# A change to a kernel

A Trainium2 kernel in Tile. Each change is traced through the code before it is run; then its result is given, and at the end why.

## The inputs

From the reference program:

~~~python
D_MODEL = 1024
BATCH = 1
SEQ = 1024
DEPTH = 1
CHUNK = 64
N_META = 16
DN_HEADS = 8
DN_DK = 128
DN_DV = 256
DN_CONV = 4
DN_QK = DN_HEADS * DN_DK
DN_V = DN_HEADS * DN_DV
SB_HEADS = 8
SB_DH = 128
SB_W = SB_HEADS * SB_DH
SB_BLOCK = 128
D_FF = -(-8 * D_MODEL // (3 * 256)) * 256
PROJ_WIDTH = 2 * DN_QK + 2 * DN_V + 2 * DN_HEADS + 3 * SB_W + 2 * D_MODEL
RMS_EPS = 1e-6
L2_EPS = 1e-6
kernel_name = 'hybrid_gdn_stickbreak_block'
_drawn_inputs = setup_inputs
def setup_inputs(seed: int = 0) -> dict:
    key = jax.random.key(seed)
    ks = jax.random.split(key, 20)
    f32 = jnp.float32
    def nrm(k, shape, fan_in):
        return jax.random.normal(k, shape, f32) * (fan_in ** -0.5)
    def gain(k, n):
        return 1.0 + 0.02 * jax.random.normal(k, (DEPTH, n), f32)
    dt = jnp.exp(jax.random.uniform(ks[7], (DEPTH, DN_HEADS), f32) * (math.log(0.1) - math.log(1e-3)) + math.log(1e-3))
    return {
        'x': jax.random.normal(ks[0], (BATCH, SEQ, D_MODEL), f32),
        'meta_tokens': jax.random.normal(ks[1], (N_META, D_MODEL), f32),
        'norm_mix_gain': gain(ks[2], D_MODEL),
        'w_in': nrm(ks[3], (DEPTH, D_MODEL, PROJ_WIDTH), D_MODEL),
        'conv_q': nrm(ks[4], (DEPTH, DN_CONV, DN_QK), DN_CONV),
        'conv_k': nrm(ks[5], (DEPTH, DN_CONV, DN_QK), DN_CONV),
        'conv_v': nrm(ks[6], (DEPTH, DN_CONV, DN_V), DN_CONV),
        'dn_a_log': jnp.log(jax.random.uniform(ks[8], (DEPTH, DN_HEADS), f32, 1.0, 16.0)),
        'dn_dt_bias': dt + jnp.log(-jnp.expm1(-dt)),
        'dn_out_norm_gain': gain(ks[9], DN_DV),
        'sb_q_norm_gain': gain(ks[10], SB_DH),
        'sb_k_norm_gain': gain(ks[11], SB_DH),
        'w_branch_dn': nrm(ks[12], (DEPTH, DN_V, D_MODEL), DN_V),
        'w_branch_sb': nrm(ks[13], (DEPTH, SB_W, D_MODEL), SB_W),
        'w_out': nrm(ks[14], (DEPTH, D_MODEL, D_MODEL), D_MODEL),
        'norm_ffn_gain': gain(ks[15], D_MODEL),
        'w_ffn_in': nrm(ks[16], (DEPTH, D_MODEL, 2 * D_FF), D_MODEL),
        'w_ffn_out': nrm(ks[17], (DEPTH, D_FF, D_MODEL), D_FF),
    }
def setup_inputs(seed=0):
    import zlib
    import numpy as np
    out = dict(_drawn_inputs(seed))
    spreads = {}
    factors = {'norm_mix_gain': 3.92,
     'dn_out_norm_gain': 8.0,
     'sb_q_norm_gain': 24.999,
     'sb_k_norm_gain': 25.452,
     'norm_ffn_gain': 12.824}
    for name, (base, spread) in spreads.items():
        noise = np.random.default_rng([zlib.crc32(name.encode()), seed]).standard_normal(out[name].shape)
        drawn = base * np.exp(spread * noise) if base else spread * noise
        out[name] = __import__('jax').numpy.asarray(drawn.astype(out[name].dtype))
    for name, factor in factors.items():
        out[name] = (out[name] * factor).astype(out[name].dtype)
    return out
~~~

## The kernel

This version passes the check below. Parts that the changes do not touch are left out, as marked.

~~~python
from contextlib import ExitStack
import numpy as np
import concourse.bass as bass
import concourse.tile as tile
from concourse import mybir
from concourse.masks import make_identity
F32 = mybir.dt.float32
R32 = mybir.dt.float32r
AF = mybir.ActivationFunctionType
ALU = mybir.AluOpType
AX = mybir.AxisListType
P = 128
D = 1024
KT = D // P
S = 1024
NM = 16
T = S + NM
NC = S // P
H = 8
DFF = 2816
NF = DFF // P
EPS = 1e-6
NK0 = 2
HSC = float(128 ** -0.5)
CONV_CHUNKS = ((0, 348), (344, 350), (690, 350))
FULL_CHUNKS = ((0, 348), (348, 346), (694, 346))
REAL_CHUNKS = ((NM, 512), (NM + 512, 512))
PIECES = ((0, 400), (400, 384), (784, 256))
def bc(ap, shape):
    return ap.broadcast_to(shape)
def build(tc, ctx, hT, w_mix, w_ab, w_bd, w_bs, w_o, w_fi, w_fo, small, adt, outT):
    nc = tc.nc
    PS = bass.MemoryType.PSUM
    DR = bass.MemoryType.DRAM
    cp = ctx.enter_context(tc.tile_pool(name="cp", bufs=1))
    wp = ctx.enter_context(tc.tile_pool(name="wp", bufs=2))
    slab = ctx.enter_context(tc.tile_pool(name="slab", bufs=16))
    dram = ctx.enter_context(tc.tile_pool(name="dram", bufs=1, space=DR))
    dramr = ctx.enter_context(tc.tile_pool(name="dramr", bufs=3, space=DR))
    psp = ctx.enter_context(tc.tile_pool(name="psp", bufs=3, space=PS))
    def pool(name, bufs, side=None):
        st = ExitStack()
        return st.enter_context(tc.tile_pool(name=name, bufs=bufs, side=side, reuse_waits="tile")), st
    def pj():
        return psp.tile([P, 512], F32, tag="pj", name="pj", bufs=3)
    def ptr():
        return psp.tile([P, 512], F32, tag="ptr", name="ptr", bufs=2)
    def pch():
        return psp.tile([P, 512], F32, tag="pch", name="pch", bufs=2)
    def pout():
        return psp.tile([P, 512], F32, tag="pout", name="pout", bufs=1)
    ident = cp.tile([P, P], F32, name="ident")
    make_identity(nc, ident)
    ones = cp.tile([P, P], F32, name="ones")
    nc.gpsimd.memset(ones, 1.0)
    nhalf = cp.tile([P, 32], F32, name="nhalf")
    nc.gpsimd.memset(nhalf, -0.5)
    def pow_nhalf(out, in_):
        n = in_.shape[-1]
        nc.gpsimd.tensor_tensor(out, in_, nhalf[: in_.shape[0], :n], op=ALU.pow)
    sm = cp.tile([P, 148], F32, name="sm")
# ... lines 62 to 64 left out
    sbqg = sm[:, 130:131]
    sbkg = sm[:, 131:132]
    gmix = sm[:, 132:140]
    gffn = sm[:, 140:148]
    ad = cp.tile([P, 16], F32, name="ad")
    nc.sync.dma_start(ad, adt.partition_broadcast(P))
    def load_w(src, into=None):
        wr = wp.tile([P, KT, P], F32, name="wr")
        nc.sync.dma_start(wr, src.rearrange("p (k c) -> p k c", c=P))
        if into is None:
            wh = wp.tile([P, KT, P], R32, name="wh")
            wl = wp.tile([P, KT, P], R32, name="wl")
        else:
            wh, wl = (into.tile([P, S], R32, tag="s", name=n).rearrange("p (k c) -> p k c", c=P) for n in ("oh", "ol"))
        nc.scalar.copy(wh, wr)
        nc.vector.tensor_tensor(wl, wr, wh.bitcast(F32), op=ALU.subtract)
        return wh, wl
    def mm3(ps, pairs):
        n = 3 * len(pairs)
        i = 0
        for (ah, al, bh, bl) in pairs:
            for (u, v) in ((ah, bh), (ah, bl), (al, bh)):
                nc.tensor.matmul(ps, u, v, start=(i == 0), stop=(i == n - 1))
                i += 1
    def projs(tiles, src, chunks):
        xh, xl = src
        for ci, (s, n) in enumerate(chunks):
            for (wh, wl), evac, m in tiles:
                ps = pj()
                mm3(ps[:m, :n], [(wh[:, k, :m], wl[:, k, :m], xh[k][:, s:s + n], xl[k][:, s:s + n])
                                 for k in range(KT)])
                evac(ci, ps[:m, :n], s, n)
    def proj(w, src, chunks, evac):
        projs([(w, evac, P)], src, chunks)
    rows_d = dram.tile([3, 9, H, P], F32, name="rows_d")
    odn_d = dram.tile([2 * H, P, S], F32, name="odn_d")
    osb_d = dram.tile([H, P, S], F32, name="osb_d")
    zs_d = dram.tile([2 * H, P, S], F32, name="zs_d")
    kt_d = dram.tile([H, P, T], F32, name="kt_d")
    kd_d = dram.tile([H, P, NC, P], F32, name="kd_d")
    tt_d = dram.tile([H, P, S], F32, name="tt_d")
    da_d = dram.tile([H, P, S], F32, name="da_d")
    gate_d = dram.tile([2 * KT, P, S], F32, name="gate_d")
    xh = [slab.tile([P, T], R32, tag="s", name=f"xh{k}") for k in range(KT)]
    xl = [slab.tile([P, T], R32, tag="s", name=f"xl{k}") for k in range(KT)]
    xn = (xh, xl)
    hxs = []
    p0ctx = ExitStack()
    p0 = p0ctx.enter_context(tc.tile_pool(name="p0", bufs=1))
    for pi, (s, n) in enumerate(PIECES):
        hx = p0.tile([P, KT, n], F32, name=f"hx{pi}")
        for k0 in (0, 4):
            nc.sync.dma_start(hx[:, k0:k0 + 4, :], hT[:, k0:k0 + 4, s:s + n])
        hxs.append(hx)
        if pi == 0:
            war = cp.tile([P, KT, 16], F32, name="war")
            nc.sync.dma_start(war, w_ab.rearrange("p (k c) -> p k c", c=16))
            wah = cp.tile([P, KT, 16], R32, name="wah")
            nc.scalar.copy(wah, war)
            wal = cp.tile([P, KT, 16], R32, name="wal")
            nc.vector.tensor_tensor(wal, war, wah.bitcast(F32), op=ALU.subtract)
            wk0 = [load_w(w_mix[8 + h]) for h in range(NK0)]
    def sums(pi):
        s, n = PIECES[pi]
        hx = hxs[pi]
        offs = [0] if pi == 0 else []
        o = NM if pi == 0 else 0
        while o < n:
            offs.append(o)
            o += P
        nj = len(offs)
        sq = p0.tile([P, KT, 400], F32, name="sq")
        for k in range(KT):
            if k % 2 == 0:
                nc.scalar.activation(sq[:, k, :n], hx[:, k], AF.Square)
            else:
                nc.vector.tensor_tensor(sq[:, k, :n], hx[:, k], hx[:, k], op=ALU.mult)
        for w in (4, 2, 1):
            nc.vector.tensor_tensor(sq[:, 0:w, :n], sq[:, 0:w, :n], sq[:, w:2 * w, :n], op=ALU.add)
        pss = ptr()
        for j, o in enumerate(offs):
            nc.tensor.matmul(pss[:, j:j + 1], sq[:, 0, o:o + P], ones[:, 0:1], start=True, stop=True)
        rr = p0.tile([P, 4], F32, name="rr", bufs=2)
        nc.vector.tensor_scalar(out=rr[:, :nj], in0=pss[:, :nj], scalar1=1.0 / D, scalar2=EPS,
                                op0=ALU.mult, op1=ALU.add)
        pow_nhalf(rr[:, :nj], rr[:, :nj])
        prow = ptr()
        for j, o in enumerate(offs):
            w = NM if pi == 0 and j == 0 else P
            nc.tensor.matmul(prow[:, o:o + w], bc(rr[:w, j:j + 1], (w, P)), ident[:w, :w], start=True, stop=True)
        return prow
    def norm(pi, prow):
        s, n = PIECES[pi]
        hx = hxs[pi]
        for k in range(KT):
            nc.vector.scalar_tensor_tensor(hx[:, k], hx[:, k], gmix[:, k:k + 1], prow[:, :n],
                                           op0=ALU.mult, op1=ALU.mult)
            nc.scalar.copy(xh[k][:, s:s + n], hx[:, k])
            (nc.gpsimd if k % 3 == 0 else nc.vector).tensor_tensor(
                xl[k][:, s:s + n], hx[:, k], xh[k][:, s:s + n].bitcast(F32), op=ALU.subtract)
    prow = [sums(0), sums(1)]
    norm(0, prow[0])
    prow.append(sums(2))
    norm(1, prow[1])
    norm(2, prow[2])
    p0ctx.close()
    gp, gp_st = pool("gp", 2)
    sml, sml_st = pool("sml", 1)
    bias = sml.tile([P, 9, H, 2], F32, name="bias")
    beta = sml.tile([P, 9, H], F32, name="beta")
    nbe = sml.tile([P, 9, H], F32, name="nbe")
    ekd = sml.tile([P, 9, H], F32, name="ekd")
    egl = sml.tile([P, 9, H], F32, name="egl")
    ttm = sml.tile([NM, H, NM], F32, name="ttm")
    dtm = sml.tile([NM, H, NM], F32, name="dtm")
    dnc, dnc_st = pool("dnc", 1)
    p1, p1_st = pool("p1", 1)
    ap_, ap_st = pool("pa", 2, "right")
    def chain(*gens):
        for g in gens:
            yield from g
    def merge(*gens):
        gens = list(gens)
        while gens:
            for g in list(gens):
                if next(g, merge) is merge:
                    gens.remove(g)
    blk = dnc.tile([P, 8], F32, name="blk")
# ... lines 193 to 196 left out
    id16 = dnc.tile([P, 16], F32, name="id16")
    nc.vector.tensor_reduce(out=id16, in_=ident.rearrange("p (b i) -> p i b", i=16), axis=AX.X, op=ALU.add)
    blk2 = dnc.tile([P, 2], F32, name="blk2")
    nc.vector.tensor_reduce(out=blk2, in_=blk.rearrange("p (k two) -> p two k", two=2), axis=AX.X, op=ALU.add)
    m16 = dnc.tile([P, 32], F32, name="m16")
    nc.gpsimd.memset(m16, 0.0)
    nc.gpsimd.tensor_copy(m16[:, 0:16], bc(blk2[:, 1:2], (P, 16)))
    gi = iter(range(2 * KT))
    def gates(n):
        for _ in range(n):
            j = next(gi)
            spill_tile(72 + j, gate_d[j], False)
            yield
    def spill_tile(m, dst, silu):
        w = load_w(w_mix[m])
        def ev(ci, ps, s, n):
            gt = gp.tile([P, 512], F32, name="gt")
            nc.scalar.activation(gt, ps, AF.Sigmoid)
            if silu:
                nc.vector.tensor_tensor(gt, gt, ps, op=ALU.mult)
            nc.sync.dma_start(dst[:, ci * 512:(ci + 1) * 512], gt)
        proj(w, xn, REAL_CHUNKS, ev)
    def conv_evac(y, m):
        def ev(ci, ps, s, n):
            o = s if ci == 0 else s + 4
            e = s + n
            nc.scalar.activation(y[:, o:e], ps[:, o - s:n], AF.Copy, scale=cw[:, m, 3:4])
            for j in (2, 1, 0):
                sh = 3 - j
                oo = max(o, sh)
                nc.vector.scalar_tensor_tensor(y[:, oo:e], ps[:, oo - s - sh:n - sh], cw[:, m, j:j + 1],
                                               y[:, oo:e], op0=ALU.mult, op1=ALU.add)
            sg = gp.tile([P, 512], F32, tag="gt", name="sg")
            nc.scalar.activation(sg[:, :e - o], y[:, o:e], AF.Sigmoid)
            nc.vector.tensor_tensor(y[:, o:e], y[:, o:e], sg[:, :e - o], op=ALU.mult)
        return ev
    def conv_tile(y, m):
        proj(load_w(w_mix[m]), xn, CONV_CHUNKS, conv_evac(y, m))
    def tokview(t):
        return t.rearrange("p (n t) -> p n t", t=P)
    full = p1.tile([P, P], F32, name="full")
    nc.gpsimd.affine_select(out=full, in_=ones, pattern=[[1, P]], compare_op=ALU.is_ge,
                            fill=0.0, base=0, channel_multiplier=-1)
    suf = p1.tile([P, P], F32, name="suf")
    nc.gpsimd.affine_select(out=suf, in_=ones, pattern=[[-1, P]], compare_op=ALU.is_gt,
                            fill=0.0, base=0, channel_multiplier=1)
    loc = p1.tile([P, P], F32, name="loc")
    nc.gpsimd.tensor_copy(loc, full)
    nc.gpsimd.memset(loc[0:64, 64:128], 0.0)
    b2m = p1.tile([P, P], F32, name="b2m")
    nc.gpsimd.memset(b2m, 0.0)
    nc.gpsimd.tensor_copy(b2m[0:64, 0:64], suf[0:64, 0:64])
    nc.gpsimd.tensor_scalar(out=b2m[64:128, 64:128], in0=full[64:128, 64:128], scalar1=-1.0, scalar2=None,
                            op0=ALU.mult)
    abT = p1.tile([16, T], F32, name="abT")
    def ev_ab(ci, ps, s, n):
        nc.scalar.copy(abT[:, s:s + n], ps)
    yk0 = [ap_.tile([P, T], F32, name="yk", bufs=4) for h in range(NK0)]
    projs([((wah, wal), ev_ab, 16)] + [(wk0[h], conv_evac(yk0[h], 8 + h), P) for h in range(NK0)],
          xn, CONV_CHUNKS)
    pab = ptr()
# ... lines 258 to 260 left out
    ab = p1.tile([P, 9, 16], F32, name="ab")
# ... lines 262 to 265 left out
    a = p1.tile([P, 9, H], F32, name="a")
    nc.vector.tensor_tensor(a, ab[:, :, 0:8], bc(ad[:, 8:16].unsqueeze(1), sh), op=ALU.add)
    nab = p1.tile([P, 9, H], F32, name="nab")
    nc.vector.scalar_tensor_tensor(nab, a, -1.0, a, op0=ALU.mult, op1=ALU.min)
    e = p1.tile([P, 9, H], F32, name="e")
    nc.scalar.activation(e, nab, AF.Exp)
    u = p1.tile([P, 9, H], F32, name="u")
    nc.vector.tensor_scalar(out=u, in0=e, scalar1=2.0, scalar2=None, op0=ALU.add)
    nc.vector.reciprocal(u, u)
    nc.vector.tensor_tensor(u, u, e, op=ALU.mult)
    u2 = p1.tile([P, 9, H], F32, name="u2")
    nc.vector.tensor_tensor(u2, u, u, op=ALU.mult)
    lnu = p1.tile([P, 9, H], F32, name="lnu")
# ... lines 279 to 284 left out
    na = p1.tile([P, 8], F32, name="na")
    nc.scalar.activation(na, ad[:, 0:8], AF.Exp)
    nc.vector.tensor_scalar(out=na, in0=na, scalar1=-1.0, scalar2=None, op0=ALU.mult)
    g = p1.tile([P, 9, H], F32, name="g")
# ... lines 289 to 296 left out
    def pgv(j):
        return pg[:, j * 72:(j + 1) * 72].rearrange("p (n h) -> p n h", h=H)
    gl = p1.tile([P, 72], F32, name="gl")
# ... lines 300 to 302 left out
    eg = p1.tile([P, 9, H], F32, name="eg")
# ... lines 304 to 310 left out
    rws = p1.tile([72, 3, P], F32, name="rws")
    nc.scalar.copy(rws, prw[:72, 0:384].rearrange("p (a b) -> p a b", b=P))
    nc.sync.dma_start(rows_d.rearrange("a n h t -> (n h) a t"), rws)
    growm = p1.tile([NM, H, NM], F32, name="growm")
    nc.sync.dma_start(growm, rows_d[0, 8, :, 0:NM].partition_broadcast(NM))
    browm = p1.tile([NM, H, NM], F32, name="browm")
# ... lines 317 to 325 left out
    def keys_a(h):
        if h < NK0:
            yk = yk0[h]
        else:
            yk = ap_.tile([P, T], F32, name="yk", bufs=4)
            conv_tile(yk, 8 + h)
        kT = ap_.tile([P, NC, P], F32, name="kT")
        so = ap_.tile([P, 9], F32, name="so")
        nc.gpsimd.memset(so[:, 8:9], 0.0)
        sq = ap_.tile([P, P], F32, name="sqx", bufs=1)
# ... lines 336 to 346 left out
        rk = ap_.tile([P, 9], F32, name="rk")
# ... lines 348 to 350 left out
    def keys_a2(h):
# ... lines 352 to 354 left out
        rkr = ap_.tile([9, P], F32, name="rkr")
        nc.scalar.copy(rkr, prk[:9, :P])
        rkd = dramr.tile([T], F32, name="rkd")
        nc.sync.dma_start(rkd[0:NM].unsqueeze(0), rkr[8:9, 0:NM])
        nc.sync.dma_start(rkd[NM:T].rearrange("(n t) -> n t", t=P), rkr[0:8, :])
        rkrow = ap_.tile([P, T], F32, name="rowx")
# ... lines 361 to 364 left out
        se = ap_.tile([P, NC], F32, name="se")
        nc.vector.tensor_tensor(se, rk[:, 0:NC], ekd[:, 0:NC, h], op=ALU.mult)
        nc.vector.tensor_tensor(kT, kT, bc(se.unsqueeze(2), (P, NC, P)), op=ALU.mult)
        nc.sync.dma_start(kd_d[h], kT)
    def keys_b(h):
        yk = kst[h]
        gr = ap_.tile([P, NC, P], F32, name="gr")
        nc.sync.dma_start(gr, rows_d[0, 0:NC, h, :].partition_broadcast(P))
        lt = ap_.tile([P, NC, P], F32, name="lt")
# ... lines 374 to 390 left out
        cmpd = ap_.tile([P, 9, 16], F32, name="cmpd")
        nc.gpsimd.memset(cmpd[:, 8, :], 0.0)
        nc.vector.tensor_tensor(cmpd[:16, 8, :], pm[:16, 0:16], dtm[:, h, :], op=ALU.mult)
        tmp = ap_.tile([P, NC, 8, 16], F32, name="tmp", bufs=1)
# ... lines 395 to 398 left out
        ld = dramr.tile([8, 16 * 144], F32, name="ld")
        nc.sync.dma_start(ld.rearrange("b (j f) -> (b j) f", j=16), cmpd.rearrange("p n i -> p (n i)"))
        lrep = ap_.tile([P, 16, 9, 16], F32, name="lrep")
# ... lines 402 to 405 left out
    def keys_c(h):
        lt, lrep = kst[h]
        X = ap_.tile([P, 9, 16], F32, name="X")
        nc.vector.tensor_copy(X, bc(id16.unsqueeze(1), (P, 9, 16)))
        for j in range(15):
            w = 15 - j
            pr = ap_.tile([P, 9, 16], F32, name="pr", bufs=1)
# ... lines 413 to 416 left out
        t32 = ap_.tile([P, NC, 32], F32, name="t32")
# ... lines 418 to 421 left out
    tmf = ap_.tile([P, NC, P], F32, name="tmf", bufs=1)
    ttu = ap_.tile([P, NC, 64], F32, name="ttu", bufs=1)
    for t_ in (tmf, ttu):
        nc.gpsimd.memset(t_, 0.0)
    BL = [slice(32 * b, 32 * b + 32) for b in range(4)]
    lo, up = slice(0, 64), slice(64, P)
    def keys_c2(h):
        lt, t32 = kst.pop(h)
        tm, tu = tmf, ttu
        def ps32(t, n):
            return t[:, 32 * n:32 * n + 32]
        def vw(t, w=32):
            return t.rearrange("p (n t) -> p n t", t=w)
# ... lines 435 to 438 left out
        m32 = ap_.tile([P, NC, 32], F32, name="m32")
# ... lines 440 to 444 left out
        xm = ap_.tile([P, NC, 32], F32, name="xm")
# ... lines 446 to 459 left out
        x32 = ap_.tile([P, NC, 32], F32, name="x32")
# ... lines 461 to 476 left out
        x64 = ap_.tile([P, NC, 64], F32, name="x64")
# ... lines 478 to 484 left out
    def dn_conv(h, js):
        for j in js:
            if (h, j) not in ycv:
                ycv[h, j] = cv.tile([P, T], F32, name=f"y{j}")
                conv_tile(ycv[h, j], h if j == 0 else 16 + 2 * h + j - 1)
    zi = iter(range(2 * H))
    def zgate(n):
        for _ in range(n):
            j = next(zi)
            spill_tile(32 + j, zs_d[j], True)
# ... lines 495 to 514 left out
    def dn_prep(h):
        kt = dp.tile([P, T], F32, name="kt")
        nc.sync.dma_start(kt, kt_d[h])
        tm = dq.tile([P, NC, P], F32, name="tm")
        nc.sync.dma_start(tm.rearrange("p n t -> p (n t)"), tt_d[h])
        da = dq.tile([P, NC, P], F32, name="da")
        nc.sync.dma_start(da.rearrange("p n t -> p (n t)"), da_d[h])
        er = dq.tile([P, NC, P], F32, name="er")
# ... lines 523 to 528 left out
        sqq = dq.tile([P, S], F32, name="sqx")
# ... lines 530 to 533 left out
        cq = dp.tile([P, 8], F32, name="cq")
# ... lines 535 to 537 left out
        cq2 = dp.tile([P, 8], F32, name="cq2")
        nc.gpsimd.tensor_tensor(cq2, cq, cq, op=ALU.mult)
        qd = dp.tile([P, NC, P], F32, name="qd")
        nc.gpsimd.tensor_tensor(qd, tokview(yq[:, NM:]), er, op=ALU.mult)
        ka = dq.tile([P, NC, 2, P], F32, name="ka")
        mt = dp.tile([P, NC, 2, P], F32, name="mt")
# ... lines 544 to 565 left out
        kdm = dp.tile([NM, P], F32, name="kdm", bufs=1)
        nc.vector.tensor_scalar(out=kdm, in0=pm[:16, 0:128], scalar1=ekd[:16, 8, h:h + 1], scalar2=None,
                                op0=ALU.mult)
        vbm = dp.tile([NM, 256], F32, name="vbm", bufs=1)
# ... lines 570 to 576 left out
        Sst = dp.tile([P, 256], F32, name="S", bufs=3)
        nc.vector.tensor_copy(Sst, ps0[:, 0:256])
        vb = dp.tile([P, NC, 256], F32, name="vb")
# ... lines 580 to 589 left out
    def dn_scan(h):
        ks, Sst, vb, qd, mt, cq, cq2 = dst_.pop(h)
        for hf in range(2):
            osb = dp.tile([P, 4, 256], F32, name="osb")
            so = dp.tile([P, 4], F32, name="so")
            for j in range(4):
# ... lines 596 to 598 left out
                rt = dp.tile([P, 256], F32, name="rt")
                nc.vector.scalar_tensor_tensor(rt, pks[:, 0:256], nbe[:, n, h:h + 1], vb[:, n, :],
                                               op0=ALU.mult, op1=ALU.add)
                if n < NC - 1:
                    pds = pch()
                    nc.tensor.matmul(pds[:, 0:256], mt[:, n, 0, :], rt, start=True, stop=True)
                    S2 = dp.tile([P, 256], F32, name="S", bufs=3)
# ... lines 606 to 615 left out
            f = dp.tile([P, 4], F32, name="f")
# ... lines 617 to 624 left out
            for v in range(2):
                zt = dp.tile([P, 512], F32, name="zt")
# ... lines 627 to 634 left out
    for h in range(H - 1):
        merge(dn_scan(h), chain(dn_prep(h + 1), gates(1)))
    dq_st.close()
    sr, sr_st = pool("sr", 1, "right")
    def split_pool(dst_h, dst_l, src):
        nc.scalar.copy(dst_h, src)
        nc.vector.tensor_tensor(dst_l, src, dst_h.bitcast(F32), op=ALU.subtract)
    sst = {}
    def sb_prep(h):
        sx = sl_[0] if h % 2 else sr
        qh = sx.tile([P, S], R32, name="qh")
        ql = sx.tile([P, S], R32, name="ql")
        kh = sx.tile([P, T], R32, name="kh")
        kl = sx.tile([P, T], R32, name="kl")
        w = load_w(w_mix[56 + h])
        ky = sr.tile([P, T], F32, name="ky")
        sqk = sr.tile([P, T], F32, name="sqk")
        def ev_k(ci, ps, s, n):
            nc.scalar.copy(ky[:, s:s + n], ps)
            nc.scalar.activation(sqk[:, s:s + n], ps, AF.Square)
        proj(w, xn, FULL_CHUNKS, ev_k)
# ... lines 656 to 660 left out
        rk = sr.tile([P, 9], F32, name="rk")
        nc.vector.tensor_scalar(out=rk, in0=pn[:, 0:9], scalar1=1.0 / 128, scalar2=EPS, op0=ALU.mult, op1=ALU.add)
        pow_nhalf(rk, rk)
        yield
        w = load_w(w_mix[48 + h])
        sqq = sr.tile([P, T], F32, name="sqk")
        def ev_q(ci, ps, s, n):
            c = slice(ci * 512, (ci + 1) * 512)
            nc.scalar.activation(sqq[:, c], ps, AF.Square)
            nc.scalar.activation(qh[:, c], ps, AF.Copy, scale=sbqg)
            nc.vector.scalar_tensor_tensor(ql[:, c], ps, sbqg, qh[:, c].bitcast(F32),
                                           op0=ALU.mult, op1=ALU.subtract)
        proj(w, xn, REAL_CHUNKS, ev_q)
        prk = ptr()
        nc.tensor.transpose(prk[:9, :P], rk, ident)
        rkr = sr.tile([9, P], F32, name="rkr")
        nc.scalar.copy(rkr, prk[:9, :P])
        rkd = dramr.tile([T], F32, name="rkd")
        nc.sync.dma_start(rkd[0:NM].unsqueeze(0), rkr[8:9, 0:NM])
        nc.sync.dma_start(rkd[NM:T].rearrange("(n t) -> n t", t=P), rkr[0:8, :])
        rkrow = sr.tile([P, T], F32, name="rkrow")
# ... lines 682 to 687 left out
        cq = sx.tile([P, 8], F32, name="cq")
        nc.vector.tensor_scalar(out=cq, in0=pn2[:, 0:8], scalar1=1.0 / 128, scalar2=EPS, op0=ALU.mult,
                                op1=ALU.add)
        pow_nhalf(cq, cq)
        ncq = sx.tile([P, 8], F32, name="ncq")
        nc.gpsimd.tensor_scalar(out=ncq, in0=cq, scalar1=-HSC, scalar2=None, op0=ALU.mult)
        nc.gpsimd.tensor_scalar(out=cq, in0=cq, scalar1=HSC, scalar2=None, op0=ALU.mult)
        yield
        w = load_w(w_mix[64 + h])
        vy = sl_[0].tile([P, T], F32, name="vy")
        def ev_v(ci, ps, s, n):
            nc.scalar.copy(vy[:, s:s + n], ps)
        proj(w, xn, FULL_CHUNKS, ev_v)
        sst[h] = (qh, ql, kh, kl, vy, cq, ncq)
        yield
    def sb_att(h):
        sl = sl_[0]
        qh, ql, kh, kl, vy, cq, ncq = sst.pop(h)
        vh = sl.tile([P, 9, P], R32, name="vh")
        vl = sl.tile([P, 9, P], R32, name="vl")
        for q in range(3):
            pvt = ptr()
            if q == 2:
                nc.tensor.transpose(pvt[:16, 0:P], vy[:, 0:NM], ident)
                split_pool(vh[:16, 8, :], vl[:16, 8, :], pvt[:16, 0:P])
            else:
                for jj in range(4):
                    o = NM + (q * 4 + jj) * P
# ... lines 716 to 718 left out
        for pr in range(NC // 2 - 1, -1, -1):
            nb = 2 * pr + 2
            wth = sl.tile([P, 9, 2, P], R32, name="wth")
            wtl = sl.tile([P, 9, 2, P], R32, name="wtl")
            for half in range(2):
                i = 2 * pr + half
                K = NM + P * (i + 1)
                nch = -(-K // 512)
                step = (-(-K // nch) + 1) // 2 * 2
                spt = sl.tile([P, T], F32, name="spt", bufs=3)
                kpt = sl.tile([P, T + 2], F32, name="kpt", bufs=2)
                qs = slice(i * P, (i + 1) * P)
                for c in range(nch):
                    s, e = c * step, min(K, (c + 1) * step)
                    pz = pch()
                    mm3(pz[:, :e - s], [(qh[:, qs], ql[:, qs], kh[:, s:e], kl[:, s:e])])
                    nc.scalar.activation(spt[:, s:e], pz[:, :e - s], AF.Sigmoid, scale=cq[:, i:i + 1])
                    nc.scalar.activation(kpt[:, s:e], pz[:, :e - s], AF.Sigmoid, scale=ncq[:, i:i + 1])
                dg = slice(K - P, K)
                nc.gpsimd.affine_select(out=spt[:, dg], in_=spt[:, dg], pattern=[[-1, P]], compare_op=ALU.is_gt,
                                        fill=0.0, base=0, channel_multiplier=1)
# ... lines 740 to 746 left out
                for b0 in range(0, i + 1, 4):
                    b1 = min(i + 1, b0 + 4)
                    pw = ptr()
                    for b in range(b0, b1):
                        nc.tensor.transpose(pw[:, (b - b0) * P:(b - b0 + 1) * P],
                                            spt[:, NM + b * P:NM + (b + 1) * P], ident)
                    split_pool(wth[:, b0:b1, half, :], wtl[:, b0:b1, half, :],
                               pw[:, :(b1 - b0) * P].rearrange("p (n t) -> p n t", t=P))
                pw = ptr()
                nc.tensor.transpose(pw[:16, 0:P], spt[:, 0:NM], ident)
                split_pool(wth[:16, 8, half, :], wtl[:16, 8, half, :], pw[:16, 0:P])
            po = pout()
            seq = [(8, 16)] + [(b, P) for b in range(nb)]
            cnt = 0
            for (b, kk) in seq:
                for (u, v) in ((vh, wth), (vh, wtl), (vl, wth)):
                    last = (cnt == 3 * len(seq) - 1)
                    if b == nb - 1:
                        nc.tensor.matmul(po[:, P:256], u[:kk, b, :], v[:kk, b, 1, :], start=False, stop=last)
                    else:
                        nc.tensor.matmul(po[:, 0:256], u[:kk, b, :],
                                         v[:kk, b, :, :].rearrange("p a b -> p (a b)"),
                                         start=(cnt == 0), stop=False)
                    cnt += 1
            ot = sl.tile([P, 256], F32, name="ot", bufs=2)
            nc.scalar.copy(ot, po[:, 0:256])
            nc.sync.dma_start(osb_d[h, :, pr * 256:(pr + 1) * 256], ot)
            yield
# ... lines 775 to 777 left out
    for st in (dp_st, cv_st, dnc_st, sml_st):
        st.close()
    sl, sl_st = pool("sl", 1)
    sl_.append(sl)
    merge(first)
    for h in range(H - 1):
        merge(sb_att(h), chain(sb_prep(h + 1), gates(1)))
    sr_st.close()
    mgp, mg_st = pool("mgp", KT, "right")
    tpr, tpr_st = pool("tpr", 2, "right")
    ctx.callback(mg_st.close)
    ctx.callback(tpr_st.close)
    HALVES = ((0, 512), (512, 512))
    late = {}
    def stage_split(src, sp_):
        hs, ls = [], []
        for k in range(KT):
            r = tpr.tile([P, S], F32, name="stg")
            nc.sync.dma_start(r, src[k])
            hh = sp_.tile([P, T if sp_ is slab else S], R32, tag="s", name="sh")
            nc.scalar.copy(hh[:, :S], r)
            ll = sp_.tile([P, T if sp_ is slab else S], R32, tag="s", name="sl")
            nc.vector.tensor_tensor(ll[:, :S], r, hh[:, :S].bitcast(F32), op=ALU.subtract)
            hs.append(hh)
            ls.append(ll)
        return hs, ls
    mg = [mgp.tile([P, S], F32, tag="s", name=f"mg{m}") for m in range(KT)]
    def branch(stage):
        src = stage_split([odn_d[8 * stage + k] if stage < 2 else osb_d[k] for k in range(KT)],
                          late["sl3"] if stage == 1 else slab)
        yield
        for m in range(KT):
            w = load_w(w_bd[m, stage] if stage < 2 else w_bs[m])
            def ev(ci, ps, s, n):
                dst = mg[m][:, s:s + n]
                if stage > 0:
                    gt = late["tp"].tile([P, 512], F32, tag="half", name="gtl")
                    nc.sync.dma_start(gt, gate_d[(stage - 1) * KT + m, :, s:s + n])
                if stage == 0:
                    nc.scalar.copy(dst, ps)
                elif stage == 1:
                    nc.vector.tensor_tensor(dst, dst, ps, op=ALU.add)
                    nc.gpsimd.tensor_tensor(dst, dst, gt, op=ALU.mult)
                else:
                    nc.vector.tensor_tensor(gt, gt, ps, op=ALU.mult)
                    nc.gpsimd.tensor_tensor(dst, dst, gt, op=ALU.add)
            proj(w, src, HALVES, ev)
            yield
    merge(sb_att(H - 1), branch(0))
    for st in (sl_st, gp_st):
        st.close()
    sl3, sl3_st = pool("sl3", 16)
    tp, tp_st = pool("tp", 2)
    ctx.callback(sl3_st.close)
    ctx.callback(tp_st.close)
    late.update(sl3=sl3, tp=tp)
    merge(branch(1))
    merge(branch(2))
    mh, ml = [], []
    for m in range(KT):
        a_ = sl3.tile([P, S], R32, tag="s", name="mh")
        nc.scalar.copy(a_[:, :S], mg[m][:, :S])
        b_ = sl3.tile([P, S], R32, tag="s", name="ml")
        nc.vector.tensor_tensor(b_[:, :S], mg[m][:, :S], a_[:, :S].bitcast(F32), op=ALU.subtract)
        mh.append(a_)
        ml.append(b_)
    h2 = [mgp.tile([P, S], F32, tag="s", name=f"h2{m}") for m in range(KT)]
    x2h = [slab.tile([P, T], R32, tag="s", name=f"x2h{k}") for k in range(KT)]
    x2l = [slab.tile([P, T], R32, tag="s", name=f"x2l{k}") for k in range(KT)]
    ssq = [tp.tile([P, 512], F32, name=f"ssq{i}", bufs=1) for i in range(2)]
    def w_out(m, halves):
        w = load_w(w_o[m])
        xr = tpr.tile([P, S], F32, name="stg")
        nc.sync.dma_start(xr, hT[:, m, NM:T])
        for i in halves:
            def ev(ci, ps, s, n):
                nc.vector.tensor_tensor(h2[m][:, s:s + n], xr[:, s:s + n], ps, op=ALU.add)
                if m == 0:
                    nc.scalar.activation(ssq[i], h2[m][:, s:s + n], AF.Square)
                else:
                    sq = tp.tile([P, 512], F32, tag="half", name="sq2")
                    nc.scalar.activation(sq, h2[m][:, s:s + n], AF.Square)
                    (nc.vector if m == KT - 1 else nc.gpsimd).tensor_tensor(ssq[i], ssq[i], sq, op=ALU.add)
            proj(w, (mh, ml), HALVES[i:i + 1], ev)
    def norm2(i):
        s, n = HALVES[i]
        pss = ptr()
        for j in range(4):
            nc.tensor.matmul(pss[:, j:j + 1], ssq[i][:, j * P:(j + 1) * P], ones[:, 0:1], start=True, stop=True)
        r2 = tp.tile([P, 4], F32, name="r2")
        nc.vector.tensor_scalar(out=r2, in0=pss[:, 0:4], scalar1=1.0 / D, scalar2=EPS, op0=ALU.mult, op1=ALU.add)
        pow_nhalf(r2, r2)
        prow = ptr()
        for j in range(4):
            nc.tensor.matmul(prow[:, j * P:(j + 1) * P], bc(r2[:, j:j + 1], (P, P)), ident, start=True, stop=True)
        for k in range(KT):
            t = tp.tile([P, 512], F32, tag="half", name="sq2")
            nc.vector.scalar_tensor_tensor(t, h2[k][:, s:s + n], gffn[:, k:k + 1], prow,
                                           op0=ALU.mult, op1=ALU.mult)
            nc.scalar.copy(x2h[k][:, s:s + n], t)
            (nc.gpsimd if k % 4 == 1 else nc.vector).tensor_tensor(
                x2l[k][:, s:s + n], t, x2h[k][:, s:s + n].bitcast(F32), op=ALU.subtract)
    for m in range(4):
        w_out(m, (0, 1))
    for m in range(4, KT):
        w_out(m, (0,))
    norm2(0)
    for m in range(4, KT):
        w_out(m, (1,))
    norm2(1)
    NK = 2
    for fc in range(NF // NK):
        acts = []
        wos = []
        for j in range(NK):
            f = fc * NK + j
            ah = sl3.tile([P, S], R32, tag="s", name="ah")
            al = sl3.tile([P, S], R32, tag="s", name="al")
            sg = tpr.tile([P, S], F32, name="stg")
            def ev_g(ci, ps, s, n):
                nc.scalar.activation(sg[:, s:s + n], ps, AF.Sigmoid)
                nc.vector.tensor_tensor(sg[:, s:s + n], sg[:, s:s + n], ps, op=ALU.mult)
            def ev_u(ci, ps, s, n):
                c = slice(s, s + n)
                nc.vector.tensor_tensor(sg[:, c], sg[:, c], ps, op=ALU.mult)
                nc.scalar.copy(ah[:, c], sg[:, c])
                nc.vector.tensor_tensor(al[:, c], sg[:, c], ah[:, c].bitcast(F32), op=ALU.subtract)
            projs([(load_w(w_fi[f]), ev_g, P), (load_w(w_fi[NF + f]), ev_u, P)], (x2h, x2l), HALVES)
            acts.append((ah, al))
            wos.append(load_w(w_fo[f], sl3))
        for m in range(KT):
            for (s, n) in HALVES:
                ps = pch()
                mm3(ps, [(wos[j][0][:, m], wos[j][1][:, m], acts[j][0][:, s:s + n], acts[j][1][:, s:s + n])
                         for j in range(NK)])
                nc.vector.tensor_tensor(h2[m][:, s:s + n], h2[m][:, s:s + n], ps, op=ALU.add)
    for m in range(KT):
        nc.sync.dma_start(outT[:, m, :], h2[m][:, :S])
def _layout(inputs):
    f = {k: np.asarray(v) for k, v in inputs.items()}
    def mt(w):
        k, m = w.shape
        return np.ascontiguousarray(
            w.reshape(k // P, P, m // P, P).transpose(2, 1, 0, 3)).reshape(m // P, P, (k // P) * P)
    hT = np.concatenate([f["meta_tokens"], f["x"][0]], axis=0).T
    hT = np.ascontiguousarray(hT.reshape(KT, P, T).transpose(1, 0, 2))
    w_in = f["w_in"][0]
    w_mix = mt(np.concatenate([w_in[:, 0:6144], w_in[:, 6160:]], axis=1))
    w_ab = np.ascontiguousarray(w_in[:, 6144:6160].reshape(KT, P, 16).transpose(1, 0, 2)).reshape(P, KT * 16)
    w_bd = mt(f["w_branch_dn"][0]).reshape(KT, P, 2, D)
    w_bd = np.ascontiguousarray(w_bd.transpose(0, 2, 1, 3))
    conv = np.concatenate([f["conv_q"][0], f["conv_k"][0], f["conv_v"][0]], axis=1)
    cw = conv.reshape(4, 32, P).transpose(2, 1, 0).reshape(P, 128)
    def col(v):
        return v.reshape(-1, P).T
    small = np.concatenate([cw, col(f["dn_out_norm_gain"][0]), col(f["sb_q_norm_gain"][0]),
                            col(f["sb_k_norm_gain"][0]), col(f["norm_mix_gain"][0]), col(f["norm_ffn_gain"][0])],
                           axis=1)
    adt = np.concatenate([f["dn_a_log"][0], f["dn_dt_bias"][0]])
    return {
        "hT": hT, "w_mix": w_mix, "w_ab": w_ab, "w_bd": w_bd, "w_bs": mt(f["w_branch_sb"][0]),
        "w_o": mt(f["w_out"][0]), "w_fi": mt(f["w_ffn_in"][0]), "w_fo": f["w_ffn_out"][0].reshape(NF, P, D),
        "small": np.ascontiguousarray(small), "adt": adt,
    }
TCOPT = dict(schedule_with_timeline_sim=True)
_ORDER = ("hT", "w_mix", "w_ab", "w_bd", "w_bs", "w_o", "w_fi", "w_fo", "small", "adt")
def _program(arrays):
    import concourse.bacc as bacc
    nc = bacc.Bacc("TRN2", target_bir_lowering=False, num_devices=1)
    args = [nc.dram_tensor(f"in_{n}_dram", arrays[n].shape, F32, kind="ExternalInput").ap() for n in _ORDER]
    out = nc.dram_tensor("out_0_dram", (P, KT, S), F32, kind="ExternalOutput").ap()
    with tile.TileContext(nc, **TCOPT) as tc, ExitStack() as ctx:
        build(tc, ctx, *args, out)
    return nc
def kernel(**inputs):
    from concourse.bass_utils import run_bass_kernel_spmd
    arrays = {k: np.ascontiguousarray(v) for k, v in _layout(inputs).items()}
    nc = _program(arrays)
    r = run_bass_kernel_spmd(nc, [{f"in_{k}_dram": v for k, v in arrays.items()}], core_ids=[0])
    o = np.asarray(r.results[0]["out_0_dram"])
    return np.ascontiguousarray(o.transpose(2, 1, 0)).reshape(1, S, D)
~~~

## The check

Each version is built for the chip and then run in the instruction-level simulator with its race detector on. The run must end, and the outputs must be finite and agree with the reference within bounds. A version can fail by a data race, a semaphore race, a deadlock, NaN or inf, wrong values, a read of memory that it has not written, or a refusal by the build. The simulator fills memory that was never written with NaN and refuses most reads of bytes that still belong to an earlier tile. Tile gives a tile its slot at its first write; tiles of one tag take their slots in the order in which the code first writes them, while other ready work may be reordered; a deadlock over slots is found when the kernel is built.

## Change 1, to the kernel above

~~~diff
--- before.py
+++ after.py
@@ -37,7 +37,8 @@
     slab = ctx.enter_context(tc.tile_pool(name="slab", bufs=16))
     dram = ctx.enter_context(tc.tile_pool(name="dram", bufs=1, space=DR))
     dramr = ctx.enter_context(tc.tile_pool(name="dramr", bufs=3, space=DR))
-    psp = ctx.enter_context(tc.tile_pool(name="psp", bufs=3, space=PS))
+    ps_st = ExitStack()
+    psp = ps_st.enter_context(tc.tile_pool(name="psp", bufs=3, space=PS))
     def pool(name, bufs, side=None):
         st = ExitStack()
         return st.enter_context(tc.tile_pool(name=name, bufs=bufs, side=side, reuse_waits="tile")), st
@@ -68,14 +69,11 @@
     gffn = sm[:, 140:148]
     ad = cp.tile([P, 16], F32, name="ad")
     nc.sync.dma_start(ad, adt.partition_broadcast(P))
-    def load_w(src, into=None):
+    def load_w(src):
         wr = wp.tile([P, KT, P], F32, name="wr")
         nc.sync.dma_start(wr, src.rearrange("p (k c) -> p k c", c=P))
-        if into is None:
-            wh = wp.tile([P, KT, P], R32, name="wh")
-            wl = wp.tile([P, KT, P], R32, name="wl")
-        else:
-            wh, wl = (into.tile([P, S], R32, tag="s", name=n).rearrange("p (k c) -> p k c", c=P) for n in ("oh", "ol"))
+        wh = wp.tile([P, KT, P], R32, name="wh")
+        wl = wp.tile([P, KT, P], R32, name="wl")
         nc.scalar.copy(wh, wr)
         nc.vector.tensor_tensor(wl, wr, wh.bitcast(F32), op=ALU.subtract)
         return wh, wl
@@ -104,6 +102,8 @@
     kd_d = dram.tile([H, P, NC, P], F32, name="kd_d")
     tt_d = dram.tile([H, P, S], F32, name="tt_d")
     da_d = dram.tile([H, P, S], F32, name="da_d")
+    h2_d = dram.tile([KT, P, S], F32, name="h2_d")
+    act_d = dram.tile([NF, P, S], F32, name="act_d")
     gate_d = dram.tile([2 * KT, P, S], F32, name="gate_d")
     xh = [slab.tile([P, T], R32, tag="s", name=f"xh{k}") for k in range(KT)]
     xl = [slab.tile([P, T], R32, tag="s", name=f"xl{k}") for k in range(KT)]
@@ -785,8 +785,6 @@
     sr_st.close()
     mgp, mg_st = pool("mgp", KT, "right")
     tpr, tpr_st = pool("tpr", 2, "right")
-    ctx.callback(mg_st.close)
-    ctx.callback(tpr_st.close)
     HALVES = ((0, 512), (512, 512))
     late = {}
     def stage_split(src, sp_):
@@ -829,7 +827,6 @@
     sl3, sl3_st = pool("sl3", 16)
     tp, tp_st = pool("tp", 2)
     ctx.callback(sl3_st.close)
-    ctx.callback(tp_st.close)
     late.update(sl3=sl3, tp=tp)
     merge(branch(1))
     merge(branch(2))
@@ -842,8 +839,6 @@
         mh.append(a_)
         ml.append(b_)
     h2 = [mgp.tile([P, S], F32, tag="s", name=f"h2{m}") for m in range(KT)]
-    x2h = [slab.tile([P, T], R32, tag="s", name=f"x2h{k}") for k in range(KT)]
-    x2l = [slab.tile([P, T], R32, tag="s", name=f"x2l{k}") for k in range(KT)]
     ssq = [tp.tile([P, 512], F32, name=f"ssq{i}", bufs=1) for i in range(2)]
     def w_out(m, halves):
         w = load_w(w_o[m])
@@ -859,6 +854,7 @@
                     nc.scalar.activation(sq, h2[m][:, s:s + n], AF.Square)
                     (nc.vector if m == KT - 1 else nc.gpsimd).tensor_tensor(ssq[i], ssq[i], sq, op=ALU.add)
             proj(w, (mh, ml), HALVES[i:i + 1], ev)
+            nc.sync.dma_start(h2_d[m, :, i * 512:(i + 1) * 512], h2[m][:, i * 512:(i + 1) * 512])
     def norm2(i):
         s, n = HALVES[i]
         pss = ptr()
@@ -871,48 +867,155 @@
         for j in range(4):
             nc.tensor.matmul(prow[:, j * P:(j + 1) * P], bc(r2[:, j:j + 1], (P, P)), ident, start=True, stop=True)
         for k in range(KT):
-            t = tp.tile([P, 512], F32, tag="half", name="sq2")
-            nc.vector.scalar_tensor_tensor(t, h2[k][:, s:s + n], gffn[:, k:k + 1], prow,
+            nc.vector.scalar_tensor_tensor(h2[k][:, s:s + n], h2[k][:, s:s + n], gffn[:, k:k + 1], prow,
                                            op0=ALU.mult, op1=ALU.mult)
-            nc.scalar.copy(x2h[k][:, s:s + n], t)
-            (nc.gpsimd if k % 4 == 1 else nc.vector).tensor_tensor(
-                x2l[k][:, s:s + n], t, x2h[k][:, s:s + n].bitcast(F32), op=ALU.subtract)
+    def block(pool_, name):
+        w_ = T if pool_ is slab else S
+        return [[pool_.tile([P, w_], R32, tag="s", name=f"{name}{q}{j}") for j in range(2)] for q in range(2)]
+    def bk(b, k):
+        return [t[:, (k % 2) * 512:(k % 2) * 512 + 512] for t in b[k // 2]]
+    def split_block(b, k, src):
+        hi, lo_ = bk(b, k)
+        nc.scalar.copy(hi, src)
+        nc.vector.tensor_tensor(lo_, src, hi.bitcast(F32), op=ALU.subtract)
+    h0, h1 = slice(0, 512), slice(512, 1024)
     for m in range(4):
         w_out(m, (0, 1))
     for m in range(4, KT):
         w_out(m, (0,))
     norm2(0)
+    b11, b21 = block(slab, "b11"), block(slab, "b21")
+    for b, o in ((b11, 0), (b21, 4)):
+        for k in range(4):
+            split_block(b, k, h2[o + k][:, h0])
     for m in range(4, KT):
         w_out(m, (1,))
     norm2(1)
-    NK = 2
-    for fc in range(NF // NK):
-        acts = []
-        wos = []
-        for j in range(NK):
-            f = fc * NK + j
-            ah = sl3.tile([P, S], R32, tag="s", name="ah")
-            al = sl3.tile([P, S], R32, tag="s", name="al")
-            sg = tpr.tile([P, S], F32, name="stg")
-            def ev_g(ci, ps, s, n):
-                nc.scalar.activation(sg[:, s:s + n], ps, AF.Sigmoid)
-                nc.vector.tensor_tensor(sg[:, s:s + n], sg[:, s:s + n], ps, op=ALU.mult)
-            def ev_u(ci, ps, s, n):
-                c = slice(s, s + n)
-                nc.vector.tensor_tensor(sg[:, c], sg[:, c], ps, op=ALU.mult)
-                nc.scalar.copy(ah[:, c], sg[:, c])
-                nc.vector.tensor_tensor(al[:, c], sg[:, c], ah[:, c].bitcast(F32), op=ALU.subtract)
-            projs([(load_w(w_fi[f]), ev_g, P), (load_w(w_fi[NF + f]), ev_u, P)], (x2h, x2l), HALVES)
-            acts.append((ah, al))
-            wos.append(load_w(w_fo[f], sl3))
+    ps_st.close()
+    psf = ctx.enter_context(tc.tile_pool(name="psf", bufs=8, space=PS, reuse_waits="tile"))
+    def pf():
+        return psf.tile([P, 512], F32, tag="pf", name="pf")
+    def product(w, b):
+        ps = pf()
+        mm3(ps, [(w[0][:, k], w[1][:, k], *bk(b, k)) for k in range(4)])
+        return ps
+    def sub(out, a, b):
+        nc.vector.tensor_tensor(out, a, b, op=ALU.subtract)
+    def add(out, a, b):
+        nc.vector.tensor_tensor(out, a, b, op=ALU.add)
+    def load_raw(src, pool_):
+        r = pool_.tile([P, KT, P], F32, tag="wr", name="wr")
+        nc.sync.dma_start(r, src.rearrange("p (k c) -> p k c", c=P))
+        return r
+    fst = {}
+    def ffn_a(f, rp, tpool):
+        rg, ru = load_raw(w_fi[f], rp), load_raw(w_fi[NF + f], rp)
+        wh = wp.tile([P, KT, P], R32, name="wh")
+        nc.scalar.copy(wh, rg)
+        wl = wp.tile([P, KT, P], R32, name="wl")
+        sub(wl, rg, wh.bitcast(F32))
+        p1 = product((wh[:, 0:4], wl[:, 0:4]), b11)
+        u = tpool.tile([P, 512], F32, tag="half", name="u")
+        nc.scalar.copy(u, p1)
+        p2 = product((wh[:, 4:8], wl[:, 4:8]), b21)
+        ac = sl3.tile([P, S], F32, tag="s", name="ac")
+        add(ac[:, h0], u, p2)
+        fst[f] = (rg, ru, u, ac)
+    def ffn_b(f):
+        rg, ru, u, ac = fst.pop(f)
+        def w_split(src):
+            hi = fp.tile([P, 4, P], R32, tag="ws", name="wsh", bufs=10)
+            lo_ = fp.tile([P, 4, P], R32, tag="ws", name="wsl", bufs=10)
+            nc.scalar.copy(hi, src)
+            sub(lo_, src, hi.bitcast(F32))
+            return hi, lo_
+        def comb(op, a, b):
+            r = fp.tile([P, 4, P], F32, tag="sc", name="sc", bufs=3)
+            nc.gpsimd.tensor_tensor(r, a, b, op=op)
+            return r
+        def gate(hs, v):
+            nc.scalar.activation(v, ac[:, hs], AF.Sigmoid)
+            nc.vector.tensor_tensor(ac[:, hs], ac[:, hs], v, op=ALU.mult)
+        def tmp():
+            return fp.tile([P, 512], F32, tag="v", name="v", bufs=2)
+        a11, a12, a21, a22 = rg[:, 0:4], rg[:, 4:8], ru[:, 0:4], ru[:, 4:8]
+        gate(h0, tmp())
+        s1 = comb(ALU.add, a21, a22)
+        s2 = comb(ALU.subtract, s1, a11)
+        p6 = product(w_split(s2), t2)
+        add(u, u, p6)
+        p5 = product(w_split(s1), t1)
+        add(ac[:, h1], u, p5)
+        s4 = comb(ALU.subtract, a12, s2)
+        p3 = product(w_split(s4), b22)
+        add(ac[:, h1], ac[:, h1], p3)
+        gate(h1, tmp())
+        s3 = comb(ALU.subtract, a11, a21)
+        p7 = product(w_split(s3), t3)
+        add(u, u, p7)
+        v = tmp()
+        add(v, u, p5)
+        nc.vector.tensor_tensor(ac[:, h1], ac[:, h1], v, op=ALU.mult)
+        p4 = product(w_split(a22), t4)
+        v = tmp()
+        sub(v, u, p4)
+        nc.vector.tensor_tensor(ac[:, h0], ac[:, h0], v, op=ALU.mult)
+        nc.sync.dma_start(act_d[f], ac)
+    t2, t1 = block(slab, "t2"), block(slab, "t1")
+    b22, t3, t4 = block(sl3, "b22"), block(sl3, "t3"), block(sl3, "t4")
+    ffn_a(0, wp, tp)
+    s_ = [tpr.tile([P, S], F32, name="stg") for _ in range(2)]
+    r2_ = [s_[k // 2][:, (k % 2) * 512:(k % 2) * 512 + 512] for k in range(4)]
+    for k in range(4):
+        sub(h2[k][:, h0], h2[k][:, h1], h2[k][:, h0])
+        sub(r2_[k], h2[4 + k][:, h1], h2[k][:, h0])
+        split_block(t2, k, r2_[k])
+    for k in range(4):
+        split_block(t1, k, h2[k][:, h0])
+    for k in range(4):
+        split_block(b22, k, h2[4 + k][:, h1])
+    for k in range(4):
+        sub(h2[k][:, h1], h2[4 + k][:, h1], h2[k][:, h1])
+        split_block(t3, k, h2[k][:, h1])
+    for k in range(4):
+        sub(h2[4 + k][:, h0], r2_[k], h2[4 + k][:, h0])
+        split_block(t4, k, h2[4 + k][:, h0])
+    tp_st.close()
+    tpr_st.close()
+    mg_st.close()
+    fp, fp_st = pool("fp", 2)
+    for f in range(NF):
+        if f + 1 < NF:
+            ffn_a(f + 1, fp if f % 2 == 0 else wp, fp)
+        ffn_b(f)
+    fp_st.close()
+    op, op_st = pool("op", 1)
+    ctx.callback(op_st.close)
+    h2 = [op.tile([P, S], F32, name=f"h3{m}") for m in range(KT)]
+    for m in range(KT):
+        nc.sync.dma_start(h2[m], h2_d[m])
+    groups = [list(range(g, min(g + 4, NF))) for g in range(0, NF, 4)]
+    for gi_, fs in enumerate(groups):
+        sp_ = (slab, sl3)[gi_ % 2]
+        ops = []
+        for f in fs:
+            pair = []
+            for src in (act_d[f], w_fo[f]):
+                r = wp.tile([P, KT, P], F32, tag="wr", name="wr").rearrange("p k c -> p (k c)")
+                nc.sync.dma_start(r, src)
+                hi, lo_ = (sp_.tile([P, T if sp_ is slab else S], R32, tag="s", name=n)[:, :S] for n in ("fh", "fl"))
+                nc.scalar.copy(hi, r)
+                sub(lo_, r, hi.bitcast(F32))
+                pair += [hi, lo_]
+            ops.append(pair)
         for m in range(KT):
+            mc = slice(m * P, (m + 1) * P)
             for (s, n) in HALVES:
-                ps = pch()
-                mm3(ps, [(wos[j][0][:, m], wos[j][1][:, m], acts[j][0][:, s:s + n], acts[j][1][:, s:s + n])
-                         for j in range(NK)])
-                nc.vector.tensor_tensor(h2[m][:, s:s + n], h2[m][:, s:s + n], ps, op=ALU.add)
-    for m in range(KT):
-        nc.sync.dma_start(outT[:, m, :], h2[m][:, :S])
+                ps = pf()
+                mm3(ps, [(wh[:, mc], wl[:, mc], ah[:, s:s + n], al[:, s:s + n]) for (ah, al, wh, wl) in ops])
+                add(h2[m][:, s:s + n], h2[m][:, s:s + n], ps)
+            if gi_ == len(groups) - 1:
+                nc.sync.dma_start(outT[:, m, :], h2[m])
 def _layout(inputs):
     f = {k: np.asarray(v) for k, v in inputs.items()}
     def mt(w):
~~~

### Trace

1. Hunks in diff order.
- `psp` moves under `ps_st`, so its 8 PSUM banks can be closed early.
- `load_w` loses `into`; tags `wr`, `wh`, `wl` of `wp` (2 slots each).
- New DRAM tiles `h2_d`, `act_d`.
- Callbacks for `mg_st`, `tpr_st`, `tp_st` removed; explicit closes follow.
- `x2h`/`x2l` removed, freeing 16 `slab` slots.
- `w_out` stores each `h2` half to `h2_d`.
- `norm2` scales `h2` in place. New `block`, `bk`, `split_block`; pool `psf` (8 banks); `ffn_a`/`ffn_b` form seven products; pools `fp`, `op`; the output stage runs in groups of 4.

2. Algebra. Gate weights are (a11, a12), up weights (a21, a22). b11 = `h2[0..3][h0]`, b21 = `h2[4..7][h0]`, b12 and b22 are the `h1` halves.
- `sub(h2[k][:, h0], h2[k][:, h1], h2[k][:, h0])` gives t1 = b12−b11. `r2_` = b22−t1 = t2. t3 = b22−b12. t4 = t2−b21, with `h2[4+k][h0]` still holding b21.
- Gate h0 = p1+p2 = a11·b11+a12·b21.
- Gate h1 = p1+p6+p5+p3. With s2 = s1−a11: p6 = s2·b22 − s2·t1, p5+p6 = a11·t1 + s2·b22, adding p1 gives a11·b12 + s2·b22, and p3 = (a12−s2)·b22 completes a11·b12+a12·b22.
- u3 = p1+p6+p7, with p7 = (a11−a21)(b22−b12). Collecting terms: u3 = a21·b11 + a22·t2.
- Up h0 = u3−p4 = a21·b11 + a22·(t2−t4) = a21·b11+a22·b21.
- Up h1 = u3+p5 = a21·b12 + a22·(t2+t1) = a21·b12+a22·b22.
All four quadrants come out right.

3. Is the residual saved before the in-place norm? The DMA into `h2_d[m, :, i*512:...]` is traced inside `w_out`, before `norm2(i)` overwrites those columns, so the write-after-read on tile `h2[m]` is a tracked dependency. m = 0..3 store both halves; m = 4..7 store half 0, then half 1. All of `h2_d` is written before `h3{m}` loads it.

4. `bk(b, k)` takes `b[k//2]` = [hi, lo], columns (k%2)·512..+512. k = 0..3 fill columns 0:1024 of all four tiles; columns 1024:1040 of the `slab` tiles are never read.

5. `slab`, 16 slots. The 16 sources of `branch(2)` are finished before `mh` is made. b11, b21, t2, t1 take 4 each: exactly 16. Groups 0, 2, 4 take 4·2·2 = 16 tiles after the last `ffn_b`; group 2 waits only on group 0's matmuls.

6. `sl3`, 16 slots. `mh`/`ml` hold 16 until the last `w_out`, which needs nothing new from `sl3`. Then `ac(0)`, b22, t3, t4 make 13, and three slots remain for later `ac`. Groups 1, 3 take 16; group 5 (f = 20, 21) takes 8.

7. Tag `wr`. `ffn_a(0, wp, tp)` holds both `wp` slots until `ffn_b(0)`. f = 0 loads f = 1 into `fp`; f = 1 loads f = 2 into `wp` after `ffn_b(0)`; f = 20 loads f = 21 into `fp`. The alternation keeps two slots sufficient. `s_` takes both `stg` slots after the last `xr` is read.

8. PSUM. `psf` opens after `ps_st.close()`. Per f the order is p1, p2 of f+1, then p6, p5, p3, p7, p4. Only p5 lives long, across p3 and p7, well inside 8 banks. Each product is 512 fp32 wide with `start=(i == 0)`. Every VectorE `add`/`sub` has at most one PSUM input, and `comb` on GpSimd reads only SBUF.

9. SBUF per partition. `cp` ≈ 3.3 KiB, `wp` 24, `slab` 16·4160 B = 65, `sl3` 64: about 156.3 KiB. `fp` = `wr` 8 + `half` 4 + `ws` 20 + `sc` 6 + `v` 4 = 42, total ≈ 198 KiB. The Trainium skill, "SBUF — State Buffer", gives about 208 KiB usable. `op` adds 32 in place of 42. Both fit.

10. Lifetime of `u` for f = 0. `ffn_a(0, wp, tp)` runs `u = tpool.tile([P, 512], F32, tag="half", name="u")` in pool `tp` and stores it in `fst[0]`. Then come `tp_st.close()` and `fp, fp_st = pool("fp", 2)`. Only afterwards does `ffn_b(0)` run `add(u, u, p6)`, `add(ac[:, h1], u, p5)`, `add(u, u, p7)`, `add(v, u, p5)` and `sub(v, u, p4)`. No line copies `u` into a living pool. `rg`, `ru` (in `wp`) and `ac` (in `sl3`) survive the close; `u(0)` does not.

11. Do the bytes overlap? `tp` and `fp` are both opened on the default side directly after `sl3`. `tp` spans about 8 KiB (`half` 4, `ssq0`, `ssq1` 2 each, `r2`), and `fp` spans 42 KiB from the same base, so `u(0)` lies under some `fp` slot. The first tag of `tp` is `half` (`gtl` in `branch(1)`); the first tag of `fp` is `wr`, written by `load_raw(w_fi[1], fp)` before `ffn_b(0)`. If tags are laid out in order of first use, `rg(1)` covers bytes 0..4095, which are both `half` slots. The layout order is not printed; `rg(1)` and `ru(1)` together need both `wr` slots.

12. Following the overlap. Pools are made with `reuse_waits="tile"`, so a new tile waits for the release of the old tile under it, and `u(0)` has readers up to `sub(v, u, p4)`.
- The DMA into `rg(1)` waits for `u(0)` to be released.
- That release needs `add(u, u, p6)`, hence p6(0).
- p6(0) has tag `pf` and is first written after p1(1) and p2(1), since `ffn_a(1)` precedes `ffn_b(0)` in the code.
- p1(1) reads `wh`, written by `nc.scalar.copy(wh, rg)` from `rg(1)`.
The chain returns to its start. If `half` of `fp` lay over `u(0)` instead, `u(1)` could be blocked without closing this cycle, so the cycle depends on step 11's layout. The Trainium skill does not say how a tile used after its pool closes is treated.

13. Later trips. From f = 1, `u` comes from `fp` tag `half` with 2 slots: `u(f+1)` and `u(f)` are live together, and `u(f+2)` follows `ffn_b(f)`. `ws` uses 10 tiles per f in 10 slots. s1 is last read before s3, the fourth `sc` tile, is written. `act_d[f]` is written for f = 0..21 before the output stage reads it, and the `outT` store sits in the last group after both halves. This change does not alter the left-out lines.

14. Weighing. Arithmetic, slot counts, PSUM and space all close. The one open fault is `u(0)`, used after `tp_st.close()` while `fp` takes its bytes; the late use is certain on every schedule. The most likely form is the slot cycle of step 12, found at build. An outright refusal of the late access ranks second, and a read of bytes already given to `rg(1)` third. A pass would need a layout that keeps the blocking tiles off `u(0)`. The forecast is a deadlock.

Verdict before the run: it deadlocks (chance of passing: 14 in 100).

### Result

The version deadlocked.

~~~text
DeadlockException: Deadlock detected!
Tile wr_18523 (needed by I-18524, InstDMACopy from kernel.py::908) is waiting for a slot of tag 'wr' (without tag= or offset=, a tile's tag is its name) of pool 'wp' (bufs=2); all of that tag's slots are held by wr_18273, wr_18275.
If the tiles on a line above must be live at the same time, raise bufs= for their tag or give some of them another tag.
  line 1058, in kernel: nc = _program(arrays)
  line 1052, in _program: with tile.TileContext(nc, **TCOPT) as tc, ExitStack() as ctx:
~~~

## Trying a fix

Step 12's cycle through `u(0)`: the held `wr_18273` and `wr_18275` are f = 0's pair in the 2 slots of `wp`, and `wr_18523` is likely f = 2's load. A repair can keep `u(0)` in a pool that stays open; `sl3` has spare slots.

~~~diff
--- before.py
+++ after.py
@@ -916,5 +916,5 @@
         sub(wl, rg, wh.bitcast(F32))
         p1 = product((wh[:, 0:4], wl[:, 0:4]), b11)
-        u = tpool.tile([P, 512], F32, tag="half", name="u")
+        u = tpool.tile([P, 512], F32, tag="s", name="u")
         nc.scalar.copy(u, p1)
         p2 = product((wh[:, 4:8], wl[:, 4:8]), b21)
@@ -964,5 +964,5 @@
     t2, t1 = block(slab, "t2"), block(slab, "t1")
     b22, t3, t4 = block(sl3, "b22"), block(sl3, "t3"), block(sl3, "t4")
-    ffn_a(0, wp, tp)
+    ffn_a(0, wp, sl3)
     s_ = [tpr.tile([P, S], F32, name="stg") for _ in range(2)]
     r2_ = [s_[k // 2][:, (k % 2) * 512:(k % 2) * 512 + 512] for k in range(4)]
~~~

`u(0)` now lies in an open pool, so `rg(1)` no longer waits for it. `sl3` holds b22, t3 and t4 in 12 slots, plus `u(0)`, `ac(0)` and `ac(1)`: 15 of 16. In `fp`, tag `s` simply replaces `half`, at the same 4 KiB, so space is unchanged. The remaining risk is a second fault that the deadlock hid, in the later trips or the output stage; their counts close, so a pass is likely. Chance of passing: 84 in 100.

The patched version passed the check.

The pass confirms that moving `u(0)` to a pool that stays open ends the deadlock, and the check found no second fault behind it; the patched version was not run on a chip. It does not show which `fp` tile lay over `u(0)`. The patch cures the fault and keeps the whole change, giving up one spare `sl3` slot while `u(0)` is live. That the two holders are f = 0's pair and that `wr_18523` is f = 2's load stay inferences from the order of the code.

## Why change 1 failed

The deciding rule is that a tile must not be used after its pool has closed, once another pool may take its bytes and that use waits for work which itself needs a tile of the new pool on those bytes. It comes from the code and the repair: only `u(0)` moved to another pool, and the later `u` tiles stay in `fp` under another tag of the same size. Before the change `tp` was closed only at the end, through `ctx.callback(tp_st.close)`, so no later pool could take its bytes.

The repair leaves `wp` at 2 slots, so the message's `bufs=` advice concerns a symptom. If an `fp` tile lies over `u(0)`, as inferred, then without the wait `u(0)` would be overwritten.

On a chip. The build stops while the instructions are being ordered, so no program exists and nothing reaches a chip.

The trace in hindsight. Step 10 decided it, and it holds.

Steps 11 and 12 rested on inferences about the layout of `fp` over `tp` and about the meaning of `reuse_waits="tile"`. The first result settles step 14's ranking: a deadlock at build, not a refusal of the late access or a stale read. It does not confirm that `rg(1)` is the tile over `u(0)`, because the message names a waiter in `wp`, not one in `fp`.

Step 7 cleared that wait in `wp`, and the patched version keeps the alternation and both slots. Its pass also agrees with the algebra, slot counts and space of steps 2 to 9, in the simulator only. The trace named no second fault, and the run found none.

To carry over. When a change closes a pool early and opens another in its place, follow every tile carried across the close, here through `fst`, to its last read and confirm that its pool is still open. In a slot deadlock, ask why the holders are never released before raising `bufs`.
